# A change to a kernel

A Trainium2 kernel in raw Bass. Each change is traced through the code before it is run; then its result is given, and at the end why.

## The inputs

From the reference program:

~~~python
D_MODEL = 1024
BATCH = 1
SEQ = 512
DEPTH = 2
HEAD_DIM = 64
N_HEADS_A = D_MODEL // (2 * HEAD_DIM)
N_KV_GROUPS = 2
HEADS_PER_GROUP = N_HEADS_A // N_KV_GROUPS
A_WIDTH = N_HEADS_A * HEAD_DIM
KV_WIDTH = N_KV_GROUPS * HEAD_DIM
ROPE_DIM = HEAD_DIM // 4
ROPE_THETA = 500000.0
CMP_BLOCK = 32
CMP_STRIDE = 16
CMP_HIDDEN = 2 * HEAD_DIM
SEL_BLOCK = 64
SEL_TOPK = 16
WINDOW = 512
Q_CHUNK = 128
N_BRANCH = 3
CONV_WIDTH = 3
B_WIDTH = D_MODEL - A_WIDTH
P_IN = A_WIDTH + 6 * KV_WIDTH + N_BRANCH * N_HEADS_A + 3 * B_WIDTH
POOL_WINDOWS = (2, 4, 8, 16)
POOL_GROUP = D_MODEL // len(POOL_WINDOWS)
D_FF = 2816
N_EVEN = (DEPTH + 1) // 2
N_ODD = DEPTH // 2
EPS = 1e-6
NEG = -1e30
kernel_name = 'hybrid_nsa_shortconv_pool_macaron'
_drawn_inputs = setup_inputs
def setup_inputs(seed: int = 0) -> dict:
    key = jax.random.key(seed)
    ks = jax.random.split(key, 20)
    f32 = jnp.float32
    def nrm(k, shape, fan_in):
        return jax.random.normal(k, shape, f32) * (fan_in ** -0.5)
    def gain(k, shape):
        return 1.0 + 0.02 * jax.random.normal(k, shape, f32)
    x = jax.random.normal(ks[0], (BATCH, SEQ, D_MODEL), f32)
    positions = jnp.broadcast_to(jnp.arange(SEQ, dtype=jnp.int32), (BATCH, SEQ))
    return {
        'x': x,
        'positions': positions,
        'ffn_norm': gain(ks[1], (DEPTH, 2, D_MODEL)),
        'ffn_w_gate': nrm(ks[2], (DEPTH, 2, D_MODEL, D_FF), D_MODEL),
        'ffn_w_up': nrm(ks[3], (DEPTH, 2, D_MODEL, D_FF), D_MODEL),
        'ffn_w_down': nrm(ks[4], (DEPTH, 2, D_FF, D_MODEL), D_FF),
        'mix_norm': gain(ks[5], (DEPTH, D_MODEL)),
        'hyb_w_in': nrm(ks[6], (N_EVEN, D_MODEL, P_IN), D_MODEL),
        'hyb_q_norm': gain(ks[7], (N_EVEN, HEAD_DIM)),
        'hyb_k_norm': gain(ks[8], (N_EVEN, N_BRANCH, HEAD_DIM)),
        'hyb_cmp_pos': 0.02 * jax.random.normal(ks[9], (N_EVEN, 2, CMP_BLOCK, HEAD_DIM), f32),
        'hyb_cmp_w1': nrm(ks[10], (N_EVEN, 2, CMP_BLOCK * HEAD_DIM, CMP_HIDDEN), CMP_BLOCK * HEAD_DIM),
        'hyb_cmp_w2': nrm(ks[11], (N_EVEN, 2, CMP_HIDDEN, HEAD_DIM), CMP_HIDDEN),
        'hyb_conv_w': nrm(ks[12], (N_EVEN, CONV_WIDTH, B_WIDTH), CONV_WIDTH),
        'hyb_w_out': nrm(ks[13], (N_EVEN, A_WIDTH + B_WIDTH, D_MODEL), A_WIDTH + B_WIDTH),
        'pool_w': nrm(ks[14], (N_ODD, len(POOL_WINDOWS), POOL_GROUP, POOL_GROUP), POOL_GROUP),
        'pool_scale': 0.5 + 0.05 * jax.random.normal(ks[15], (N_ODD, D_MODEL), f32),
    }
def setup_inputs(seed=0):
    import zlib
    import numpy as np
    out = dict(_drawn_inputs(seed))
    spreads = {}
    factors = {'ffn_norm': 3.444,
     'hyb_q_norm': 8.0,
     'hyb_k_norm': 8.0,
     'hyb_cmp_pos': 8.0,
     'pool_scale': 8.0}
    for name, (base, spread) in spreads.items():
        noise = np.random.default_rng([zlib.crc32(name.encode()), seed]).standard_normal(out[name].shape)
        drawn = base * np.exp(spread * noise) if base else spread * noise
        out[name] = jnp.asarray(drawn.astype(out[name].dtype))
    for name, factor in factors.items():
        out[name] = (out[name] * factor).astype(out[name].dtype)
    return out
~~~

## The kernel

This version passes the check below. Parts that the changes do not touch are left out, as marked.

~~~python
from contextlib import ExitStack
import numpy as np
import concourse.bass as bass
from concourse import mybir
F32 = mybir.dt.float32
F32R = mybir.dt.float32r
BF16 = mybir.dt.bfloat16
I32 = mybir.dt.int32
ALU = mybir.AluOpType
ACT = mybir.ActivationFunctionType
AX_X = mybir.AxisListType.X
P = 128
T = 512
D = 1024
KD = D // P
# ... lines 16 to 18 left out
DH = 64
HEADS = 8
NQ = 4
NC = 31
NCP = 32
# ... lines 24 to 31 left out
FIRST, LAST = 2, KF // 2 - 1
STEPS = LAST - FIRST + 1
FORMS = 7
HALVES = STEPS - 1
TAIL_TILES = KF - 2 * HALVES
H = T // 2
WP = KD * P
# ... lines 39 to 58 left out
def u_last(ffn, d):
    return u_form(ffn, LAST, FORMS + d) + (ffn == 2 and d == KD - 1)
# ... lines 61 to 64 left out
def step_landed_by(ffn, s):
    each = 128 * len(range(FIRST + (s - FIRST) % 2, LAST + 1, 2)) + 32
# ... lines 67 to 73 left out
for ffn in range(4):
# ... lines 75 to 95 left out
STATS = ["x0", "x1", "ks", "kw", "q0", "q1", "q2", "kc", "q3", "x2", "x3", "x4", "x5"]
AUX = ["gains", "rows", "t_vs", "t_vw", "t_gates", "t_hid", "w2", "rot_kc", "t_vc"]
LAST_P = 23
ROTATED = {"ks": (0, 1), "kw": (1, 1), "q0": (0, 2), "q3": (0, 5)}
OUT_PARTS = ((0, 2), (2, 4), (4, 6), (6, 7))
R_FFN, R_MIX, R_PSC, R_CONV, R_QN, R_KN, R_POS, N_ROWS = 0, 32, 48, 56, 68, 69, 72, 104
# ... lines 102 to 132 left out
        for at, many in ((0, w), (N_BAND, counts)):
            c[:, N_CONST + at + BAND_AT[g]:N_CONST + at + BAND_AT[g] + P - 1 + w] = inside / many - (later == 0)
    return c
def circle_parts():
    out, rest = [], 2 * np.pi
    for bits in (9, 20):
        part = np.floor(rest * 2.0 ** bits) / 2.0 ** bits
# ... lines 140 to 148 left out
def build(nc, A, out):
    with ExitStack() as ctx:
        def sb(name, shape, dt=F32, where=ctx):
            return where.enter_context(nc.sbuf_tensor(name, shape, dt))
        def sem(name):
            return ctx.enter_context(nc.semaphore(name))
        consts = sb("consts", [P, N_CONST])
        ident_b = sb("ident_b", [P, P], BF16)
        ones_r = sb("ones_r", [P, P], F32R)
        mask_b = sb("mask_b", [P, P + NQ * NCP], BF16)
        cols = sb("cols", [P, N_ROWS])
        x_t = sb("x_t", [P, KD * T])
# ... lines 161 to 168 stand in the diff
        w_lo = sb("w_lo", [P, 3 * WP], F32R)
        with ExitStack() as at_sums:
            ss_parts = sb("ss_parts", [P, 2, T], F32R, at_sums)
        work = sb("work", [P, 2, T])
        scratch = sb("scratch", [P, 4, T])
        work2, sq, ss, ms = (scratch[:, i, :] for i in range(4))
        rstd = sb("rstd", [P, T])
        cos_t = sb("cos_t", [P, TE])
        sin_t = sb("sin_t", [P, TE])
        w2_raw = sb("w2_raw", [P, 2, 2, DH])
        half = sb("half", [P, 1])
        token = sb("token", [P, 80])
        sums_t, root_t, rstd_t, one_col, eps_q_col = (token[:, a:b] for a, b in ((0, 8), (8, 12), (12, 16), (16, 17), (17, 18)))
        ang, turns, step_ = sin_t[:, 0:T], cos_t[:, 0:T], raw[:, 3, KH2 * P - T:KH2 * P]
# ... lines 183 to 196 stand in the diff
                turn_lo = sb("turn_lo", [P, KD * T], F32R, turn_ctx)
            spare = sb("spare", [P, 2 * KD * T], F32, form_ctx)
        with ExitStack() as mix_ctx:
            def mb(name, shape, dt=F32):
                return sb(name, shape, dt, mix_ctx)
# ... lines 202 to 234 left out
        ps_s = ctx.enter_context(nc.psum_tensor("ps_s", [P, 4, T], F32))
        ps_y = ctx.enter_context(nc.psum_tensor("ps_y", [P, 2, T], F32))
        ps_stat = ctx.enter_context(nc.psum_tensor("ps_stat", [P, T], F32))
        ps_aux = ctx.enter_context(nc.psum_tensor("ps_aux", [P, T], F32))
# ... lines 239 to 261 left out
        x_ready = sem("x_ready")
# ... lines 263 to 271 left out
        gate_scaled = sem("gate_scaled")
# ... lines 273 to 277 left out
        aux_done = sem("aux_done")
# ... lines 279 to 342 left out
        xt_hi_ready = sem("xt_hi_ready")
# ... lines 344 to 359 left out
        part_added = sem("part_added")
# ... lines 361 to 369 left out
        def weight(w, n, first, end):
            return w[:, W_AT[n] + first:W_AT[n] + end]
# ... lines 372 to 390 left out
        def split_shapes(n):
# ... lines 392 to 398 left out
            if n in U_GROUP:
                return mix_at(U_GROUP.index(n)), lambda w: w
            return raw[:, SLOT[n], 0:BLOCKS[n] * P], lambda w: w
        def q_of(ffn, s):
            return STEPS * ffn + s - FIRST
        def turn_at(f):
# ... lines 405 to 421 stand in the diff
        def differences(c):
            return (spare[:, 2 * WP:4 * WP], pair_gu[:, :, :, :].rearrange("p a b c -> p (a b c)"))[c].rearrange(
                "p (t k c) -> p t k c", t=4, k=2)
        def tile_of(tensor, d):
            return tensor[:, bass.ds(d * T, T)]
        turned_banks = [ps_y[:, 0, :], ps_y[:, 1, :], ps_stat[:, :], ps_s[:, 3, :], ps_s[:, 1, :], ps_aux[:, :],
                        ps_y[:, 0, :], ps_y[:, 1, :]]
        squared_tokens = [work[:, 0, :], work[:, 1, :], *(scratch[:, i, :] for i in range(4)), rstd[:, :], cos_t[:, 0:T]]
# ... lines 430 to 439 left out
        def f32(ap):
            return ap.bitcast(F32)
# ... lines 442 to 458 left out
        def _(sp):
# ... lines 460 to 509 left out
            def load_last(ffn, half):
                sp.wait_ge(lo_ready, u_form(ffn, LAST - 1 + half, 6) + 1)
                w = A["ffn_w_down"][ffn // 2, ffn % 2][:, half * 4 * P:(half + 1) * 4 * P]
                each = TAIL_TILES // 2
# ... lines 514 to 590 left out
            for first, end in OUT_PARTS:
                sp.wait_ge(out_copied, end)
                sp.dma_start(out[0, :, first * P:end * P].rearrange("(q p) f -> p q f", p=P),
                             out_rows[:, :, first * P:end * P]).then_inc(out_stored, 16)
            sp.wait_ge(end_copied[1], 1)
            sp.dma_start(out[0, 2 * P:4 * P, D - P:D].rearrange("(q p) f -> p q f", p=P),
                         out_rows[:, 2:4, D - P:D]).then_inc(out_stored, 16)
            sp.wait_ge(out_stored, 16 * (len(OUT_PARTS) + 2))
        @block.tensor
        def _(pe):
            mm = nc.tensor.matmul
            def three(bank, hi, lo, x_hi, x_lo, first, last, **kw):
                mm(bank, hi, x_hi, start=first, stop=False, **kw)
                mm(bank, hi, x_lo, start=False, stop=False, **kw)
                return mm(bank, lo, x_hi, start=False, stop=last, **kw)
            def stat(index, weights, source, cols_=T):
                at_least(pe, ms_ready, index)
                mm(ps_stat[:, 0:cols_], weights, source, start=True, stop=True).then_inc(stat_done, 1)
            def total_stat(version):
# ... lines 610 to 612 left out
                mm(ps_stat[:, :], ones_r[:, :], ss_parts[:, 1, :], start=False, stop=True).then_inc(stat_done, 1)
            def high_first(bank, n, tiles, x_hi, x_lo, k0, first):
                pe.wait_ge(hi_ready, n + 1)
                for k in tiles:
                    hi = weight(w_hi, n, k * P, (k + 1) * P)
# ... lines 618 to 620 left out
                for k in tiles:
                    mm(bank, weight(w_lo, n, k * P, (k + 1) * P), tile_of(x_hi, k0 + k), start=False, stop=False)
            def first_unit():
                for place, k in enumerate(FIRST_ORDER):
                    if place == 2:
                        turn_x(NQ - 1, range(4, KD - 1))
                        for q in range(NQ):
                            turn_x(q, (KD - 1,))
                    hi, lo = (weight(w, 0, k * P, (k + 1) * P) for w in (w_hi, w_lo))
# ... lines 630 to 643 stand in the diff
                    if midway and k == midway[0]:
                        midway[1]()
# ... lines 646 to 652 stand in the diff
                for u in range(4):
                    n, f = U_FFN[ffn] + 4 * i + u, 2 * i + u // 2
                    at_least(pe, up_scaled if u % 2 else gate_scaled, 4 * ffn + f - 1)
                    fresh = peeled and u == 0
                    if peeled and version == 0:
# ... lines 658 to 660 left out
                        if u >= 2:
                            pe.wait_ge(x_ready, COPY_ORDER.index(4 if u == 2 else 3) + 1)
                    if peeled and version == 5 and u < 2:
                        if u == 0:
# ... lines 665 to 671 stand in the diff
                            spread_rstd()
                            turn_rows()
            def first_pair(n):
# ... lines 675 to 682 stand in the diff
                        block_of(m, k)
                for m in range(2):
                    for k in range(KD // 2, KD):
                        if m == 0:
                            pe.wait_ge(xg_lo_ready, KD * XG_OF[5] + k + 1)
                        last_mm = block_of(m, k)
                    last_mm.then_inc(unit_done, 1)
            def spread_rstd():
                pe.wait_ge(const_landed, 16)
                pe.wait_ge(diag_ready, 1)
                for q in range(NQ):
                    last_mm = mm(ps_stat[:, q * P:(q + 1) * P], ones, work2[:, q * P:(q + 1) * P], start=True, stop=True)
                last_mm.then_inc(stat_done, 1)
            def turn_rows():
                pe.wait_ge(rows_landed, 16 * 8)
                pe.wait_ge(x_ready, COPY_ORDER.index(5) + 1)
                nc.tensor.transpose(ps_aux[:, 0:N_ROWS], rows[:, :], ident[0:N_ROWS, 0:N_ROWS]).then_inc(aux_done, 1)
            def leave(d):
                pe.wait_ge(x_ready, KD * 6 + d + 1)
                at_least(pe, out_copied, d - 3)
                for q in range(NQ):
                    t = nc.tensor.transpose(ps_s[:, d % 4, q * P:(q + 1) * P], x_t[:, d * T + q * P:d * T + (q + 1) * P],
                                            ident)
                t.then_inc(out_turned, 1)
            def leave_last():
                for h in range(2):
                    pe.wait_ge(x_ready, KD * 7 + h)
                    pe.wait_ge(out_copied, 4 + h)
                    for q in range(2):
                        at = (KD - 1) * T + (2 * h + q) * P
                        t = nc.tensor.transpose(ps_s[:, 3 - 3 * h, q * P:(q + 1) * P], x_t[:, at:at + P], ident)
# ... lines 714 to 720 stand in the diff
                return mm(bank, token_lo, w_h, start=False, stop=k == 1)
            def mix_group(g):
                pe.wait_ge(lo_ready, U_GROUP[g] + 1)
                pe.wait_ge(xg_lo_ready, KD * XG_OF[4] + 2 * g + 2)
                for b in range(NQ):
                    for k in range(2):
                        last_mm = mix(g, b, k)
                last_mm.then_inc(unit_done, 1)
# ... lines 729 to 735 stand in the diff
                    pe.wait_ge(last_folded, q)
                elif m == 1:
# ... lines 738 to 749 left out
                    pe.wait_ge(xt_lo_ready, 2 * ffn + 2)
                pe.wait_ge(lo_ready, n + 1)
# ... lines 752 to 764 stand in the diff
                r, c = h // 2, ffn
                if r == 0:
# ... lines 767 to 769 left out
                for i in range(2):
                    n = u_half(ffn, h, i)
                    if h:
                        pe.wait_ge(part_added, 4 * HALVES * c + 4 * (h - 1) + 2 * i + 2)
                    pe.wait_ge(lo_ready, n + 1)
                    for e in range(2):
                        for k in range(4):
                            at, f = (2 * k + e) * P, turn_at(4 * r + k)
                            last_mm = three(half_bank(2 * i + e), weight(w_hi, n, at, at + P), weight(w_lo, n, at, at + P),
                                            turn_hi[:, f:f + T], turn_lo[:, f:f + T], k == 0, k == 3)
                    last_mm.then_inc(unit_done, 1)
            def last_round(ffn, version_out):
                c = ffn
                def blocks(d, tiles):
# ... lines 784 to 802 stand in the diff
                        leave(KD - 3)
                        leave(KD - 2)
# ... lines 805 to 808 left out
                    if ffn == 3:
                        leave(d - 2)
# ... lines 811 to 823 left out
            nc.tensor.transpose(ps_aux[:, 0:R_MIX], rows[0:R_MIX, :], ident[0:R_MIX, 0:R_MIX]).then_inc(aux_done, 1)
            def turn_x(q, tiles):
                pe.wait_ge(x_landed[NQ * (tiles[0] // 4) + q], 16)
                for d in tiles:
                    if d == 5 and q == 0:
                        pe.wait_ge(aux_free, 1)
                    if d >= 6 and q == 0:
                        pe.wait_ge(x_ready, COPY_ORDER.index(d - 6) + 1)
# ... lines 832 to 842 left out
            def aux_start(name, i=0):
                pe.wait_ge(aux_free, AUX.index(name) + i)
# ... lines 845 to 854 left out
            def gates():
                pe.wait_ge(proj_scaled, 3)
                pe.wait_ge(gate_w_ready, 1)
                for k in range(KD):
                    group = slice(k % 4 * 32, k % 4 * 32 + 32)
                    last_mm = mm(ps_s[group, 2, :], gate_w[:, k, :], tile_of(x_t, k), start=k < 4, stop=k >= 4)
                last_mm.then_inc(gates_done, 1)
            def turn_gates():
                aux_start("t_gates")
                pe.wait_ge(proj_scaled, 7)
                for q in range(NQ):
                    last_mm = mm(ps_aux[:, q * 24:(q + 1) * 24], vt[:, q * P:(q + 1) * P], select, start=True, stop=True)
                last_mm.then_inc(aux_done, 1)
            def compress():
# ... lines 869 to 872 left out
                for h in range(2):
                    for k in range(KD):
                        for c in range(2):
                            at = c * 2 * T + (h * KD + k) * 2 * NCP
                            last_mm = mm(ps_s[c * DH:(c + 1) * DH, 3, 0:P], qf[:, at:at + 2 * NCP], w1_raw[:, c, h, k * P:(k + 1) * P],
# ... lines 878 to 896 left out
            def project_four(b, i, extra=None, fresh=False):
                for u in range(4):
                    project(U_LOOP + 4 * b + u, i, 8 + 4 * b + u,
                            midway=(5, lambda: head_stat("q3" if b else "q0", sq[:, :], i)) if u == 1 else
# ... lines 901 to 912 left out
            for c in range(2):
                last_mm = mm(ps_aux[:, c * 2 * NCP:(c + 1) * 2 * NCP], w2_raw[:, c, :, :].rearrange("p g d -> p (g d)"),
# ... lines 915 to 1029 left out
            def from_attention(d):
                n = U_OUT + d
                for k in range(4):
                    last_mm = three(ps_s[:, 2 + d % 2, :], weight(w_hi, n, k * P, (k + 1) * P),
# ... lines 1034 to 1047 left out
            def token_sums():
                pe.wait_ge(token_total, 1)
                for b in range(NQ):
                    last_mm = mm(ps_aux[:, b:b + 1], ss[:, b * P:(b + 1) * P], one_col, start=True, stop=True)
                last_mm.then_inc(stat_done, 1)
            def band_product(d):
                g, bank = d // 2, band_banks[d]
# ... lines 1055 to 1062 left out
                for b in range(NQ):
                    cols_ = band(g, b)
                    last_mm = mm(bank[:, b * P:b * P + cols_.shape[1]], z_t[:, b, d * P:(d + 1) * P], cols_, start=b == 0,
# ... lines 1066 to 1092 left out
        def _(act):
            def copy(dst, src):
                return nc.scalar.copy(dst, src)
            def split(n, i=0):
                n += 4 * i
                at_least(act, unit_done, n - 2)
                if n in FORM_OF:
                    ffn, s, m = FORM_OF[n]
                    if m in MADE_AS and s == FIRST:
                        act.wait_ge(s_made, 4 * ffn + MADE_AS[m])
                    elif m in MADE_AS:
                        act.wait_ge(s_summed[s % 2], summed_by(ffn, s, MADE_AS[m]))
                    else:
                        act.wait_ge(step_landed[(s - FIRST) % 2], step_landed_by(ffn, s))
                elif n in HALF_OF:
                    act.wait_ge(half_landed, half_landed_by(*HALF_OF[n][:2]))
                elif n in LAST_OF:
                    ffn, d = LAST_OF[n]
                    act.wait_ge(step_landed[(LAST - 1 + d // 4 - FIRST) % 2], last_landed_by(ffn, d))
                elif n in U_GROUP:
                    act.wait_ge(mix_landed, 16 * 4)
                else:
                    act.wait_ge(raw_landed[SLOT[n]], landed_by(n))
                source, shaped = split_shapes(n)
                copy(shaped(weight(w_hi, n, 0, BLOCKS[n] * P)), source).then_inc(hi_ready, 1)
            def negate(ffn, s):
                act.wait_ge(step_landed[(s - FIRST) % 2], step_landed_by(ffn, s))
                a21 = quarter_row(s, 1, 0)
                nc.scalar.activation(a21, a21, ACT.Copy, scale=-1.0).then_inc(negated, 1)
                act.wait_ge(lo_ready, u_form(ffn, s - 1, 3) + 1)
                if s - 1 == FIRST:
                    act.wait_ge(s_made, 4 * ffn + 3)
# ... lines 1125 to 1138 stand in the diff
                act.wait_ge(ss_step, KD * (version + 1))
                copy(ss_parts[:, 0, :], ss[:, :]).then_inc(ss_hi_ready, 1)
            def root(name, width, cols_=T, i=0):
                index = STATS.index(name) + i
                act.wait_ge(stat_done, index + 1)
                at_least(act, root_ready, index)
                query = name[0] == "q"
                nc.scalar.activation(ms[:, 0:cols_], ps_stat[:, 0:cols_], ACT.Sqrt, scale=1.0 if query else 1.0 / width,
                                     bias=eps_q_col if query else eps_col[:, :]).then_inc(ms_ready, 1)
            def scale_x(ffn, c, gain):
                x = x_t[:, :].rearrange("p (h k c) -> p h k c", h=2, k=4)
                for h in range(2):
                    for k in range(2):
                        at = gain + 4 * h + 2 * c + k
                        last = nc.scalar.activation(scaled_x(c)[:, h, k, :], x[:, h, 2 * c + k, :], ACT.Copy,
                                                    scale=cols[:, at:at + 1])
# ... lines 1155 to 1161 stand in the diff
                    act.wait_ge(gate_scaled, f + u + 1)
                    nc.scalar.activation(work[:, u % 2, :], work[:, u % 2, :], ACT.Silu).then_inc(silu_ready, 1)
                def high(u):
                    act.wait_ge(a_ready, f + u + 1)
                    copy(tile_of(turn_hi, u), work[:, u % 2, :]).then_inc(act_hi_ready, 1)
# ... lines 1167 to 1204 left out
            def last_high(ffn):
                act.wait_ge(a_ready, 4 * ffn + 4)
                copy(tile_of(turn_hi, 3), work[:, 1, :]).then_inc(act_hi_ready, 1)
# ... lines 1208 to 1210 left out
            def pair_high(ffn, s):
                at = turn_at(2 * s)
                act.wait_ge(pair_product, q_of(ffn, s) + 1)
                copy(turn_hi[:, at:at + 2 * T], work[:, :, :].rearrange("p a t -> p (a t)")).then_inc(turn_hi_ready, 1)
            def snapshot(ffn, s, m):
# ... lines 1216 to 1218 left out
                copy(kept(m), form_banks(m).rearrange("p j (l c) -> p j l c", l=2)).then_inc(snapped, 1)
            def step(ffn, s):
# ... lines 1221 to 1240 left out
                    split(n + 10)
                if ffn == 0 and s == LAST - 2:
# ... lines 1243 to 1250 stand in the diff
                        split(u_last(ffn, d) + 3)
                    if ffn < 3:
                        take_x(version_out, d, gain, d % 2)
            def square_tokens(h, q):
                act.wait_ge(x_landed[NQ * h + q], 16)
                at = NQ * h + q
                nc.scalar.activation(squared_tokens[at], x_in[:, q, h * T:(h + 1) * T], ACT.Square,
                                     accum_out=sums_t[:, at:at + 1]).then_inc(token_sq, 1)
            def first_high(d):
                if d == 0:
# ... lines 1261 to 1267 stand in the diff
                    square_tokens(1, q)
                act.wait_ge(ss_step, KD)
                nc.scalar.activation(root_t, root_t, ACT.Sqrt, scale=1.0 / D, bias=eps_col[:, :]).then_inc(ms_ready, 1)
            def run_ffn(ffn, version, version_out, gain):
# ... lines 1272 to 1297 left out
            def rope_tables():
                act.wait_ge(const_landed, 16)
                copy(ones_r[:, :], ones)
                copy(ident_b[:, :], ident).then_inc(consts_cast, 1)
                copy(mask_b[:, :], consts[:, C_MASK:C_CMASK + NQ * NCP]).then_inc(consts_cast, 1)
# ... lines 1303 to 1309 left out
            act.dma_start(rows[R_FFN:R_MIX, :], A["ffn_norm"].rearrange("l h (k p) -> (l h k) p", p=P)).then_inc(gains_landed, 16)
# ... lines 1311 to 1410 left out
            def exps(j, s):
# ... lines 1412 to 1415 left out
                for g in range(2):
                    last = nc.scalar.activation(prob_of(s)[:, g * T:g * T + width], ps_s[:, 2 * (s % 2) + g, 0:width],
# ... lines 1418 to 1426 left out
            def take_probs(j, s):
# ... lines 1428 to 1431 left out
                copy(turned(pair % 2)[:, 0, 0:c + 1, c % 2, :],
                     ps_y[:, 0, 0:(c + 1) * P].rearrange("p (k q) -> p k q", q=P)).then_inc(pt_by_act, 1)
            def split_output(j, half_of):
                act.wait_ge(pv_done, 4 * j + half_of + 3)
                at = j * T + half_of * 2 * P
                copy(o_hi[:, at:at + 2 * P], ps_aux[:, half_of * 2 * P:(half_of + 1) * 2 * P]).then_inc(o_hi_ready, 1)
# ... lines 1438 to 1462 left out
            for d in range(KD):
                split(U_OUT + d + 2)
                take_x(2, d, R_FFN + 8)
            run_ffn(1, 2, 3, R_FFN + 16)
            run_ffn(2, 3, 4, R_MIX + KD)
            def scale_tokens(half, b):
                nc.scalar.activation(z_t[:, b, half * T:(half + 1) * T], z_banks[half][b], ACT.Copy,
# ... lines 1470 to 1476 stand in the diff
            nc.scalar.preload_act_table(ACT.Sqrt)
            split(U_GROUP[2])
            split(U_GROUP[3])
# ... lines 1480 to 1486 stand in the diff
            for b in (0, 2):
                scale_tokens(0, b)
# ... lines 1489 to 1497 left out
            copy(out_rows[:, 0:2, D - P:D], ps_s[:, 3, 0:2 * P].rearrange("p (q f) -> p q f", q=2)).then_inc(end_copied[0], 1)
            act.wait_ge(end_copied[0], 1)
            act.dma_start(out[0, 0:2 * P, D - P:D].rearrange("(q p) f -> p q f", p=P),
                          out_rows[:, 0:2, D - P:D]).then_inc(out_stored, 16)
        @block.vector
        def _(dve):
            tt = nc.vector.tensor_tensor
            stt = nc.vector.scalar_tensor_tensor
# ... lines 1506 to 1511 left out
            def split(n, i=0):
                n += 4 * i
                dve.wait_ge(hi_ready, n + 1)
                source, shaped = split_shapes(n)
                tt(shaped(weight(w_lo, n, 0, BLOCKS[n] * P)), source, shaped(f32(weight(w_hi, n, 0, BLOCKS[n] * P))),
                   ALU.subtract).then_inc(lo_ready, 1)
# ... lines 1518 to 1520 left out
            def invert(name, dst, cols_=T, i=0):
                if name[0] != "x":
                    at_least(dve, gained, head_tiles(name) - 1 + i)
                dve.wait_ge(ms_ready, STATS.index(name) + i + 1)
# ... lines 1525 to 1531 stand in the diff
                nc.vector.tensor_copy(out_rows[:, :, d * P:(d + 1) * P],
                                      ps_s[:, d % 4, :].rearrange("p (q f) -> p q f", q=NQ)).then_inc(out_copied, 1)
            def x_forms(ffn, c):
# ... lines 1535 to 1538 left out
                x, t = scaled_x(c), differences(c)
                b11, b12, b21, b22 = x[:, 0, :, H:T], x[:, 0, :, 0:H], x[:, 1, :, H:T], x[:, 1, :, 0:H]
                tt(t[:, 0, :, :], b11, b12, ALU.subtract).then_inc(t_step, 1)
                tt(t[:, 2, :, :], b22, b12, ALU.subtract)
                dve.wait_ge(t_step, 2 * i + 1)
                stt(t[:, 1, :, :], t[:, 0, :, :], -1.0, b22, ALU.mult, ALU.subtract).then_inc(t_step, 1)
                dve.wait_ge(t_step, 2 * i + 2)
# ... lines 1546 to 1552 stand in the diff
                dve.wait_ge(lo_ready, U_FFN[ffn] + 8)
                stt(s1, quarter_row(FIRST, 1, 0), -1.0, quarter_row(FIRST, 1, 1), ALU.mult, ALU.subtract).then_inc(s_made, 1)
            def sum_3(ffn):
# ... lines 1556 to 1558 left out
            def sum_2(ffn):
# ... lines 1560 to 1562 left out
                tt(a11, a11, s1, ALU.add).then_inc(s_made, 1)
            def sum_4(ffn):
# ... lines 1565 to 1567 left out
                tt(a12, a12, quarter_row(FIRST, 0, 0), ALU.add).then_inc(s_made, 1)
            def first_pairs(ffn, version):
                n, f = U_FFN[ffn], 4 * ffn
# ... lines 1571 to 1577 stand in the diff
                        dve.wait_ge(a_ready, f + u)
                    tt(work2[:, :], plain_bank(u, 1), rstd[:, :], ALU.mult).then_inc(up_scaled, 1)
                def product_of(u):
                    a = work[:, u % 2, :]
# ... lines 1582 to 1584 left out
                def low_of(u):
                    dve.wait_ge(act_hi_ready, f + u + 1)
                    tt(tile_of(turn_lo, u), work[:, u % 2, :], f32(tile_of(turn_hi, u)), ALU.subtract).then_inc(act_lo_ready, 1)
                if version == 0:
# ... lines 1589 to 1591 left out
                    x_forms(ffn, 0)
                    dve.wait_ge(stat_done, 1)
                    nc.vector.tensor_copy(rstd[:, :], ps_stat[:, :]).then_inc(root_ready, 1)
# ... lines 1595 to 1600 stand in the diff
                    sum_squares()
                    split(n + 3)
                    sums_low(version)
                    split(n + 4)
                    invert("x5", rstd[:, :])
# ... lines 1606 to 1610 left out
                else:
# ... lines 1612 to 1616 left out
                    invert(f"x{version}", rstd[:, :])
                    split(n + 4)
                    gate_of(0)
# ... lines 1620 to 1628 stand in the diff
                    x_forms_low(ffn, 0)
                    up_of(1)
                    low_of(0)
# ... lines 1632 to 1702 left out
            def product(q):
# ... lines 1704 to 1706 left out
                tt(work[:, :, :], pair_gu[:, 0, :, :], pair_gu[:, 1, :, :], ALU.mult).then_inc(pair_product, 1)
            def pair_low(ffn, s):
                at = turn_at(2 * s)
# ... lines 1710 to 1712 left out
            def add_half(ffn, h, i):
                before = 4 * HALVES * ffn + KD * (h // 2 - 1) + h % 2 * 4 + 2 * i
                dve.wait_ge(unit_done, u_half(ffn, h, i) + 1)
                if h > 1:
                    dve.wait_ge(part_added, before + 2)
                for e in range(2):
                    x = tile_of(x_t, h % 2 * 4 + 2 * i + e)
                    stt(x, half_bank(2 * i + e), 0.5, x, ALU.mult, ALU.add).then_inc(part_added, 1)
            def step(ffn, s):
# ... lines 1722 to 1730 left out
                tt(c11, c11, rstd_of(H, 2), ALU.mult).then_inc(pair_scaled, 1)
# ... lines 1732 to 1741 left out
                left = pair_gu[:, :, :, 0:H]
                tt(left, left, rstd_of(0, 2, 2), ALU.mult).then_inc(pair_scaled, 1)
                scale_last(ffn, s)
                if s < LAST:
                    product(q)
                    add_half(ffn, s - FIRST, 0)
# ... lines 1748 to 1755 stand in the diff
                    if ffn == 3 and d == KD - 1:
                        leave(KD - 3)
                        leave(KD - 2)
# ... lines 1759 to 1761 left out
                    if ffn < 3:
                        xg_low(version_out, d, gain)
                    elif 1 < d < KD - 1:
                        leave(d - 2)
            def add_last(ffn, d):
                dve.wait_ge(unit_done, u_last(ffn, d) + 1)
                dve.wait_ge(part_added, 4 * HALVES * (ffn + 1) - KD + d + 1)
                parts = 2 if ffn == 3 and d == KD - 1 else 1
# ... lines 1770 to 1776 stand in the diff
                                      ps_s[:, 0, 0:2 * P].rearrange("p (q f) -> p q f", q=2)).then_inc(end_copied[1], 1)
            def copy_x(d):
                dve.wait_ge(x_turned, d + 1)
# ... lines 1780 to 1786 stand in the diff
                    copy_x(d)
                dve.wait_ge(token_sq, 2 * NQ)
                tt(root_t, sums_t[:, 0:NQ], sums_t[:, NQ:2 * NQ], ALU.add).then_inc(ss_step, KD)
# ... lines 1790 to 1792 left out
                for q in range(NQ):
                    last = ts(work2[:, q * P:(q + 1) * P], ident, rstd_t[:, q:q + 1], None, ALU.mult)
                last.then_inc(diag_ready, 1)
            def positions():
                dve.wait_ge(aux_done, AUX.index("rows") + 1)
                nc.vector.tensor_copy(cols[:, R_MIX:N_ROWS], ps_aux[:, R_MIX:N_ROWS]).then_inc(aux_free, 1)
            def angles():
                dve.wait_ge(const_landed, 16)
                dve.wait_ge(pos_landed, 16)
                nc.vector.tensor_copy(pos_f[:, :], pos_i[:, :]).then_inc(pos_ready, 1)
                dve.wait_ge(pos_ready, 1)
                ts(ang, pos_f[:, :], freq, None, ALU.mult).then_inc(angle_ready, 1)
                dve.wait_ge(angle_ready, 1)
            def sum_squares():
# ... lines 1807 to 1810 left out
                tt(ss[:, :], sq_tiles[:, 0, :], sq_tiles[:, 1, :], ALU.add).then_inc(ss_step, KD)
# ... lines 1812 to 1820 left out
            dve.wait_ge(aux_done, 1)
            nc.vector.tensor_copy(cols[:, 0:R_MIX], ps_aux[:, 0:R_MIX]).then_inc(aux_free, 1)
# ... lines 1823 to 1832 left out
            def scaled(n, p, dst, src_rows=slice(0, P), i=0):
                dve.wait_ge(unit_done, n + 1 + 4 * i)
                bank = ps_y[:, 0, :] if p == LAST_P else ps_s[:, p % 4, :]
# ... lines 1836 to 2231 left out
~~~

## The check

Each version is built for the chip and then run in the instruction-level simulator with its race detector on. The run must end, and the outputs must be finite and agree with the reference within bounds. A version can fail by a data race, a semaphore race, a deadlock, NaN or inf, wrong values, a read of memory that it has not written, or a refusal by the build. The simulator fills memory that was never written with NaN and refuses most reads of bytes that still belong to an earlier tile. The race detector takes semaphore waits and drains, with what follows from them, as order. Queue order serves between TensorE's matmuls and transposes, except in the row-tile case below; on another engine it does not order a compute instruction's write after an earlier compute instruction's read, whatever the distance. It also counts as data races, when nothing orders them, two engines on one PSUM bank and 32-partition quadrant, reads included; two matmuls from different row tiles of one tiling mode into one bank and quadrant; and two Pool instructions in which different Q7 cores both read or both write the same 16 partitions, the cores being counted from each operand's start partition. A wait on an engine's compute instruction covers its earlier compute instructions. Most reads of SBUF or PSUM bytes last written under another tensor's name are refused, padding included.

## Change 1, to the kernel above

~~~diff
--- before.py
+++ after.py
@@ -161,8 +161,7 @@
         with ExitStack() as before_output:
             xg = sb("xg", [P, 2 * KD * T], F32R, before_output)
         out_rows = sb("out_rows", [P, NQ, D])
-        behind_output = sb("behind_output", [P, KD * T])
-        out_flat = out_rows[:, :, :].rearrange("p q d -> p (q d)")
+        sb("behind_output", [P, KD * T])
         xg_hi, xg_lo = xg[:, 0:KD * T], xg[:, KD * T:2 * KD * T]
         raw = sb("raw", [P, 4, KH2 * P])
         w_hi = sb("w_hi", [P, 3 * WP], F32R)
@@ -183,14 +182,13 @@
         eps_col = sb("eps_col", [P, 1])
         with ExitStack() as once:
             x_in = sb("x_in", [P, NQ, D], F32, once)
-            sb("before_rows", [P, 4 * WP], F32, once)
+            sb("before_rows", [P, 7 * WP - P], F32, once)
             rows = sb("rows", [N_ROWS, P], F32, once)
             pos_i = sb("pos_i", [P, T], I32, once)
             pos_f = sb("pos_f", [P, T], F32, once)
         with ExitStack() as form_ctx:
             raw_b = sb("raw_b", [P, 4 * WP], F32, form_ctx)
             xt = sb("xt", [P, 2 * 4 * 4 * H], F32R, form_ctx)
-            xt_hi, xt_lo = xt[:, 0:4 * 4 * H], xt[:, 4 * 4 * H:2 * 4 * 4 * H]
             pair_gu = sb("pair_gu", [P, 2, 2, T], F32, form_ctx)
             with ExitStack() as turn_ctx:
                 turn_hi = sb("turn_hi", [P, KD * T], F32R, turn_ctx)
@@ -405,17 +403,28 @@
             return f % KD * T
         def half_bank(d):
             return (ps_y[:, 0, :], ps_y[:, 1, :], ps_stat[:, :], ps_aux[:, :])[d % 4]
-        def quarters_of_x(tensor):
-            return tensor[:, :].rearrange("p (t k c) -> p t k c", t=4, k=4)
         def parts_of(ap):
             return ap[:, :].rearrange("p (l c) -> p l c", l=2)
         def form_banks(m):
             return ps_s[:, 2:4, :] if m in (1, 3, 5) else ps_s[:, 0:2, :]
         def plain_bank(f, up):
-            return ps_y[:, f % 2, :] if up and f >= 2 else ps_s[:, 2 * up + f % 2, :]
+            if f >= 2:
+                return ps_y[:, f - 2, :] if up else (ps_stat[:, :], ps_aux[:, :])[f - 2]
+            return ps_s[:, 2 * up + f, :]
+        def last_bank(d):
+            return ps_aux[:, :] if d == 2 else ps_y[:, d % 2, :]
         def kept(m):
-            rows = behind_output[:, 0:4 * T] if m == 2 else out_flat[:, 0:4 * T]
-            return rows.rearrange("p (j l c) -> p j l c", j=2, l=2)[:, :, :, 0:H]
+            rows = out_rows[:, :, :].rearrange("p q d -> p (q d)").rearrange("p (k h l c) -> p k h l c", k=4, h=2, l=2)
+            return rows[:, 2:4, 0, :, :] if m == 2 else rows[:, 0:2, 0, :, :]
+        FLAT = 1
+        def x_tile(part, d, version=0):
+            if version == FLAT:
+                return tile_of((xg_hi, xg_lo)[part], d)
+            return xg[:, bass.ds(d * 2 * T, 2 * T)].rearrange("p (h l c) -> p h l c", h=2, l=2)[:, :, part, :]
+        def like(version, ap):
+            return ap if version == FLAT else parts_of(ap)
+        def quarters_of_x(part):
+            return xt[:, :].rearrange("p (t k l c) -> p t k l c", t=4, k=4, l=2)[:, :, :, part, :]
         def scaled_x(c):
             return (pair_gu[:, :, :, :].rearrange("p a b c -> p (a b c)"), spare[:, 6 * WP:8 * WP])[c].rearrange(
                 "p (h k c) -> p h k c", h=2, k=2)
@@ -630,14 +639,14 @@
                     pe.wait_ge(xg_hi_ready, place + 1)
                     if place == 0:
                         pe.wait_ge(hi_ready, 1)
-                    mm(ps_s[:, 0, :], hi, tile_of(xg_hi, k), start=place == 0, stop=False)
+                    mm(parts_of(ps_s[:, 0, :]), hi, x_tile(0, k), start=place == 0, stop=False)
                     pe.wait_ge(xg_lo_ready, place + 1)
-                    mm(ps_s[:, 0, :], hi, tile_of(xg_lo, k), start=False, stop=False)
+                    mm(parts_of(ps_s[:, 0, :]), hi, x_tile(1, k), start=False, stop=False)
                     if place == 0:
                         pe.wait_ge(lo_ready, 1)
-                    last_mm = mm(ps_s[:, 0, :], lo, tile_of(xg_hi, k), start=False, stop=place == KD - 1)
+                    last_mm = mm(parts_of(ps_s[:, 0, :]), lo, x_tile(0, k), start=False, stop=place == KD - 1)
                 last_mm.then_inc(unit_done, 1)
-            def unit(n, i, bank, x_hi, x_lo, k0=0, first=True, last=True, version=None, midway=None):
+            def unit(n, i, bank, x_hi, x_lo, k0=0, first=True, last=True, version=None, midway=None, of_tile=tile_of):
                 n += 4 * i
                 pe.wait_ge(lo_ready, n + 1)
                 for k in range(BLOCKS[n]):
@@ -646,7 +655,7 @@
                     if version is not None:
                         pe.wait_ge(xg_lo_ready, KD * XG_OF[version] + k + 1)
                     last_mm = three(bank, weight(w_hi, n, k * P, (k + 1) * P), weight(w_lo, n, k * P, (k + 1) * P),
-                                    tile_of(x_hi, k0 + k), tile_of(x_lo, k0 + k),
+                                    of_tile(x_hi, k0 + k), of_tile(x_lo, k0 + k),
                                     first and k == 0, last and k == BLOCKS[n] - 1)
                 last_mm.then_inc(unit_done, 1)
             def up(ffn, version, i, peeled):
@@ -665,7 +674,7 @@
                             first_pair(n)
                         continue
                     stat_unit, stat_place = (2, 6) if version == 5 else (1, 4)
-                    unit(n, 0, plain_bank(f, u % 2), xg_hi, xg_lo, version=version if fresh else None,
+                    unit(n, 0, parts_of(plain_bank(f, u % 2)), 0, 1, version=version if fresh else None, of_tile=x_tile,
                          midway=(stat_place, lambda: total_stat(version)) if peeled and u == stat_unit and version else None)
                     if peeled and version == 0:
                         if u == 2:
@@ -675,8 +684,8 @@
                 pe.wait_ge(lo_ready, n + 2)
                 pe.wait_ge(x_ready, KD * 5 + 2)
                 def block_of(m, k):
-                    return three(ps_s[:, 2 * m, :], weight(w_hi, n + m, k * P, (k + 1) * P),
-                                 weight(w_lo, n + m, k * P, (k + 1) * P), tile_of(xg_hi, k), tile_of(xg_lo, k), k == 0, k == KD - 1)
+                    return three(parts_of(ps_s[:, 2 * m, :]), weight(w_hi, n + m, k * P, (k + 1) * P),
+                                 weight(w_lo, n + m, k * P, (k + 1) * P), x_tile(0, k), x_tile(1, k), k == 0, k == KD - 1)
                 for k in range(KD // 2):
                     pe.wait_ge(xg_lo_ready, KD * XG_OF[5] + k + 1)
                     for m in range(2):
@@ -714,7 +723,7 @@
                     t.then_inc(end_turned, 1)
             def mix(g, b, k):
                 n, bank = U_GROUP[g], z_banks[g // 2][b][:, g % 2 * 2 * P:(g % 2 + 1) * 2 * P]
-                token_hi, token_lo = (x[:, (2 * g + k) * T + b * P:(2 * g + k) * T + (b + 1) * P] for x in (xg_hi, xg_lo))
+                token_hi, token_lo = (x_tile(part, 2 * g + k)[:, b // 2, b % 2 * P:(b % 2 + 1) * P] for part in range(2))
                 w_h, w_l = (weight(w, n, k * 2 * P, (k + 1) * 2 * P) for w in (w_hi, w_lo))
                 mm(bank, token_hi, w_h, start=k == 0, stop=False)
                 mm(bank, token_hi, w_l, start=False, stop=False)
@@ -729,7 +738,7 @@
             def form(ffn, s, m):
                 q, n = q_of(ffn, s), u_form(ffn, s, m)
                 if m == 0 and s == FIRST:
-                    pe.wait_ge(gate_scaled, 4 * ffn + 4)
+                    pe.wait_ge(gate_scaled, 4 * ffn + 2)
                 elif m == 1 and s == FIRST:
                     pe.wait_ge(up_scaled, 4 * ffn + 2)
                 elif m == 0:
@@ -752,13 +761,13 @@
                 for j in range(2):
                     bank = form_banks(m)[:, j, :]
                     for k in range(4):
-                        x_at = (k + 4 * (m > 0)) * T + (0 if m == 5 else H)
-                        t_at = ({2: 1, 4: 2, 6: 3}.get(m, 0) * 4 + k) * H
-                        x_both = parts_of(xg)[:, :, x_at:x_at + H] if m in (0, 1, 5) else parts_of(xt)[:, :, t_at:t_at + H]
+                        x_at = 2 * T * (k + 4 * (m > 0)) + (0 if m == 5 else T)
+                        t_at = ({2: 1, 4: 2, 6: 3}.get(m, 0) * 4 + k) * T
+                        x_both = xg[:, x_at:x_at + T] if m in (0, 1, 5) else xt[:, t_at:t_at + T]
                         at = (4 * j + k) * P
-                        mm(parts_of(bank), weight(w_hi, n, at, at + P), x_both, start=m in (0, 1, 3) and k == 0, stop=False,
+                        mm(bank, weight(w_hi, n, at, at + P), x_both, start=m in (0, 1, 3) and k == 0, stop=False,
                            skip_group_check=True)
-                        last_mm = mm(bank[:, H:T], weight(w_lo, n, at, at + P), x_both[:, 0, :], start=False, stop=k == 3,
+                        last_mm = mm(bank[:, H:T], weight(w_lo, n, at, at + P), x_both[:, 0:H], start=False, stop=k == 3,
                                      skip_group_check=True)
                 last_mm.then_inc(unit_done, 1)
             def half_round(ffn, h):
@@ -784,19 +793,21 @@
                     n = u_last(ffn, d)
                     for k in tiles:
                         f = turn_at(2 * HALVES + k)
-                        last_mm = three(ps_y[:, d % 2, :], weight(w_hi, n, k * P, (k + 1) * P), weight(w_lo, n, k * P, (k + 1) * P),
+                        last_mm = three(last_bank(d), weight(w_hi, n, k * P, (k + 1) * P), weight(w_lo, n, k * P, (k + 1) * P),
                                         turn_hi[:, f:f + T], turn_lo[:, f:f + T], k == 0, k == TAIL_TILES - 1)
                     return last_mm
                 pe.wait_ge(turn_lo_ready, q_of(ffn, LAST))
-                for d in range(2):
-                    pe.wait_ge(part_added, 4 * HALVES * (c + 1) - 2)
+                for d in range(3):
+                    pe.wait_ge(part_added, 4 * HALVES * (c + 1) - (2 if d < 2 else 0))
                     pe.wait_ge(lo_ready, u_last(ffn, d) + 1)
                     blocks(d, range(TAIL_TILES - 2))
                 pe.wait_ge(turn_lo_ready, q_of(ffn, LAST) + 1)
-                for d in range(2):
+                for d in range(3):
                     blocks(d, range(TAIL_TILES - 2, TAIL_TILES)).then_inc(unit_done, 1)
-                for d in range(2, KD):
-                    pe.wait_ge(x_ready, KD * version_out + d - 1)
+                    if ffn == 3 and d == 2:
+                        leave(0)
+                for d in range(3, KD):
+                    pe.wait_ge(x_ready, KD * version_out + (2 if d == 4 else d - 1))
                     pe.wait_ge(lo_ready, u_last(ffn, d) + 1)
                     if ffn == 3 and d == KD - 1:
                         blocks(d, range(TAIL_TILES // 2))
@@ -1125,14 +1136,14 @@
                 else:
                     act.wait_ge(s_summed[(s - 1) % 2], summed_by(ffn, s - 1, 3))
                 nc.scalar.activation(s1, quarter_row(s, 1, 1), ACT.Copy, scale=-1.0).then_inc(negated, 1)
-            def xg_high(d, gain):
-                nc.scalar.activation(tile_of(xg_hi, d), tile_of(x_t, d), ACT.Copy,
+            def xg_high(version, d, gain):
+                nc.scalar.activation(x_tile(0, d, version), like(version, tile_of(x_t, d)), ACT.Copy,
                                      scale=cols[:, bass.ds(gain + d, 1)]).then_inc(xg_hi_ready, 1)
             def take_x(version, d, gain, odd=None):
                 at_least(act, ss_step, KD * version + d - 1)
                 act.wait_ge(x_ready, KD * version + d + 1)
                 if gain is not None:
-                    xg_high(d, gain)
+                    xg_high(version, d, gain)
                 nc.scalar.activation(square_of(d % 2 if odd is None else odd), tile_of(x_t, d),
                                      ACT.Square).then_inc(sq_ready, 1)
             def sums_high(version):
@@ -1155,7 +1166,9 @@
                 last.then_inc(x_scaled, 1)
             def x_forms_high(ffn, c):
                 act.wait_ge(t_made, 2 * ffn + c + 1)
-                copy(quarters_of_x(xt_hi)[:, :, 2 * c:2 * c + 2, :], differences(c)).then_inc(xt_hi_ready, 1)
+                if ffn == 0:
+                    act.wait_ge(aux_done, AUX.index("rows") + 1)
+                copy(quarters_of_x(0)[:, :, 2 * c:2 * c + 2, :], differences(c)).then_inc(xt_hi_ready, 1)
             def first_pairs(ffn):
                 n, f = U_FFN[ffn], 4 * ffn
                 def silu(u):
@@ -1243,8 +1256,8 @@
                     rope_tables()
                     nc.scalar.preload_act_table(ACT.Silu)
             def last_round(ffn, version_out, gain):
+                split(u_last(ffn, 2))
                 pair_of_silu(q_of(ffn, LAST))
-                split(u_last(ffn, 2))
                 pair_high(ffn, LAST)
                 for d in range(KD if ffn != 2 else KD - 2):
                     if d < KD - 1 and u_last(ffn, d) + 3 < U_END:
@@ -1261,7 +1274,7 @@
                     act.wait_ge(x_ready, 1)
                 else:
                     act.wait_ge(x_turned, d + 1)
-                nc.scalar.activation(tile_of(xg_hi, d), turned_banks[d] if d else tile_of(x_t, 0), ACT.Copy,
+                nc.scalar.activation(x_tile(0, d), parts_of(turned_banks[d] if d else tile_of(x_t, 0)), ACT.Copy,
                                      scale=cols[:, R_FFN + d:R_FFN + d + 1]).then_inc(xg_hi_ready, 1)
             def first_root():
                 for q in range(1, NQ):
@@ -1470,7 +1483,7 @@
                                      scale=rstd_t[:, b:b + 1]).then_inc(z_by_act, 1)
             def pooled(d):
                 act.wait_ge(x_ready, KD * 5 + d + 1)
-                xg_high(d, R_FFN + 24)
+                xg_high(5, d, R_FFN + 24)
                 nc.scalar.activation(sq_tiles[:, d, :], tile_of(x_t, d), ACT.Square).then_inc(sq_ready, 1)
             split(U_GROUP[1])
             take_x(4, KD - 2, R_MIX + KD)
@@ -1480,7 +1493,7 @@
             act.wait_ge(ss_step, KD * 4 + KD - 2)
             act.wait_ge(x_ready, KD * 4 + KD)
             nc.scalar.activation(square_of(KD - 1), tile_of(x_t, KD - 1), ACT.Square).then_inc(sq_ready, 1)
-            xg_high(KD - 1, R_MIX + KD)
+            xg_high(4, KD - 1, R_MIX + KD)
             act.wait_ge(stat_done, STATS.index("x4") + 1)
             nc.scalar.activation(root_t, ps_aux[:, 0:NQ], ACT.Sqrt, scale=1.0 / D, bias=eps_col[:, :]).then_inc(ms_ready, 1)
             act.wait_ge(root_ready, STATS.index("x4") + 1)
@@ -1525,7 +1538,7 @@
                 nc.vector.reciprocal(dst, ms[:, 0:cols_]).then_inc(root_ready, 1)
             def xg_low(version, d, gain):
                 dve.wait_ge(xg_hi_ready, KD * XG_OF[version] + d + 1)
-                stt(tile_of(xg_lo, d), tile_of(x_t, d), cols[:, bass.ds(gain + d, 1)], f32(tile_of(xg_hi, d)),
+                stt(x_tile(1, d, version), like(version, tile_of(x_t, d)), cols[:, bass.ds(gain + d, 1)], f32(x_tile(0, d, version)),
                     ALU.mult, ALU.subtract).then_inc(xg_lo_ready, 1)
             def leave(d):
                 dve.wait_ge(out_turned, d + 1)
@@ -1546,7 +1559,7 @@
                 tt(t[:, 3, :, :], b21, t[:, 1, :, :], ALU.add).then_inc(t_made, 1)
             def x_forms_low(ffn, c):
                 dve.wait_ge(xt_hi_ready, 2 * ffn + c + 1)
-                tt(quarters_of_x(xt_lo)[:, :, 2 * c:2 * c + 2, :], differences(c), f32(quarters_of_x(xt_hi)[:, :, 2 * c:2 * c + 2, :]),
+                tt(quarters_of_x(1)[:, :, 2 * c:2 * c + 2, :], differences(c), f32(quarters_of_x(0)[:, :, 2 * c:2 * c + 2, :]),
                    ALU.subtract).then_inc(xt_lo_ready, 1)
             def sum_1(ffn):
                 dve.wait_ge(step_landed[0], step_landed_by(ffn, FIRST))
@@ -1571,7 +1584,7 @@
                 def gate_of(u):
                     dve.wait_ge(unit_done, n + 2 * u + 1)
                     dve.wait_ge(root_ready, STATS.index(f"x{version}") + 1)
-                    tt(work[:, u % 2, :], ps_s[:, u % 2, :], rstd[:, :], ALU.mult).then_inc(gate_scaled, 1)
+                    tt(work[:, u % 2, :], plain_bank(u, 0), rstd[:, :], ALU.mult).then_inc(gate_scaled, 1)
                 def up_of(u):
                     dve.wait_ge(unit_done, n + 2 * u + 2)
                     if u:
@@ -1595,6 +1608,8 @@
                     gate_of(0)
                     up_of(0)
                     split(n + 4)
+                    positions()
+                    angles()
                     x_forms(ffn, 1)
                     split(n + 5)
                 elif version == 5:
@@ -1620,9 +1635,6 @@
                     up_of(0)
                     split(n + 5)
                 product_of(0)
-                if ffn == 0:
-                    positions()
-                    angles()
                 if ffn in (0, 3):
                     split(n + 6)
                     gate_of(1)
@@ -1748,8 +1760,8 @@
                     pair_low(ffn, s)
                     split(n + 10)
             def last_round(ffn, version_out, gain):
+                split(u_last(ffn, 2))
                 product(q_of(ffn, LAST))
-                split(u_last(ffn, 2))
                 pair_low(ffn, LAST)
                 for d in range(KD if ffn != 2 else KD - 2):
                     n = u_last(ffn, d)
@@ -1770,7 +1782,7 @@
                 for h in range(parts):
                     each = T // parts
                     x = x_t[:, d * T + h * each:d * T + (h + 1) * each]
-                    stt(x, ps_y[:, d % 2, h * each:(h + 1) * each], 0.5, x, ALU.mult, ALU.add).then_inc(x_ready, 1)
+                    stt(x, last_bank(d)[:, h * each:(h + 1) * each], 0.5, x, ALU.mult, ALU.add).then_inc(x_ready, 1)
             def end_low():
                 dve.wait_ge(end_turned, 2)
                 nc.vector.tensor_copy(out_rows[:, 2:4, D - P:D],
@@ -1780,7 +1792,7 @@
                 nc.vector.tensor_copy(tile_of(x_t, d), turned_banks[d]).then_inc(x_ready, 1)
             def first_low(d):
                 dve.wait_ge(xg_hi_ready, FIRST_ORDER.index(d) + 1)
-                stt(tile_of(xg_lo, d), turned_banks[d] if d else tile_of(x_t, 0), cols[:, R_FFN + d:R_FFN + d + 1], f32(tile_of(xg_hi, d)),
+                stt(x_tile(1, d), parts_of(turned_banks[d] if d else tile_of(x_t, 0)), cols[:, R_FFN + d:R_FFN + d + 1], f32(x_tile(0, d)),
                     ALU.mult, ALU.subtract).then_inc(xg_lo_ready, 1)
             def first_rstd():
                 for d in COPY_ORDER[2:]:
~~~

### Trace

1. Hunks in order.
- Allocation: `behind_output` loses its handle and `out_flat` goes. `before_rows` grows to `7 * WP - P`, and `xt_hi`/`xt_lo` go.
- Helpers: `plain_bank` puts gates 2 and 3 in `ps_stat` and `ps_aux`. `last_bank(2)` is `ps_aux`. `kept` lies wholly in `out_rows`. `x_tile` interleaves hi and lo by token half, with version 1 flat, and `quarters_of_x` does the same in `xt`.
- PE: `first_unit`, `unit`, `first_pair`, `mix` and `form` use the new layout. Form 0 waits for `gate_scaled` 4·ffn+2. `last_round` opens with three d.
- ACT: `xg_high` takes a version, `x_forms_high` waits for `aux_done`, and `split(u_last(ffn, 2))` moves up.
- DVE: the same layouts and the same split move. `positions()` and `angles()` move before `x_forms(ffn, 1)`.

2. Layout of the shared region, in words from its start, WP=1024. `x_in` is 0..4WP, `before_rows` 4WP..11WP-128, `rows` 11WP-128..11WP, `pos_i` 11WP..11WP+512, `pos_f` up to 12WP. `raw_b` is 0..4WP and `xt` 4WP..12WP, so `once` stays below `pair_gu`. In `xt`, quarter (t,k) starts at 4WP+(4t+k)·512. `rows` therefore lies in t=3, k=1, lo part. `pos_i` is t=3, k=2 and `pos_f` is t=3, k=3.

3. Can `xt` overwrite `rows` before PE reads it? That part is written by `x_forms_low(0, 0)`, after `xt_hi_ready` 1. ACT now issues that behind `act.wait_ge(aux_done, AUX.index("rows") + 1)`, value 2, raised by `turn_rows`. Ordered.

4. Can `xt` overwrite the positions? k=2 and 3 belong to c=1. The hi copy waits for `t_made` 2, from `x_forms(0, 1)`, which DVE issues after `angles()`. Since a wait on a compute instruction covers that engine's earlier compute ones, the reads of `pos_i` and `pos_f` are covered. The moved calls are what makes this safe.

5. Does the earlier `positions()` close a cycle? DVE waits for `aux_done` 2 after `up_of(0)` and `split(n + 4)`. PE raises it after unit u=2, right behind `spread_rstd()`, whose `stat_done` DVE has already met for `gate_of(0)`. `turn_rows` needs DMA data and `x_ready` of tile 5, an early copy. ACT's new wait follows `t_made` 1. Its place among ACT's splits is left out, and `t_made` 1 itself follows DVE work that needs those early splits. No cycle in the printed lines.

6. Layout of `xg`. Tile d occupies 1024 words as (h, l, c), 256 each. `x_tile(part, d)` has shape [128, 2, 256], and `parts_of` gives banks and `x_t` the same shape. In `form`, `x_at = 2T·tile + T` selects [hi | lo] of tokens 256..511, and offset 0 serves m=5. The hi product fills both bank halves and `x_both[:, 0:H]` is hi for the lo weights, added in H:T. For `xt`, t_at = (4t+k)·512 agrees with `"p (t k l c)"`. `mix` with b=3 takes h=1, columns 128..255, which are tokens 384..511. Values agree.

7. Operand shapes. `quarters_of_x(...)[:, :, 2c:2c+2, :]` has steps 2048, 512, 1 with counts 4, 2, 256, three free dims. The Trainium skill's scalar-operand page calls the tensor-tensor layout three 3-D patterns, and its SBUF page takes partitions separately from dim 0. It fits.

8. Is `kept` disjoint from live `xg`? `rows[:, 0:2, 0]` and `[:, 2:4, 0]` are tiles 0..3 at h=0, hi and lo. Forms 0, 1 and 5 read tiles 0..3 at h=1, tiles 4..7 at h=1 and tiles 4..7 at h=0. No form reads the kept bytes. The plain units do, but they precede the form units on PE whose completion a snapshot needs. Shape stays [128, 2, 2, 256] against the bank view.

9. The next writers over `kept`. ACT's `xg_high` waits for `x_ready` of the last round, behind DVE's earlier reads. DVE's `xg_low` waits for ACT's `xg_hi_ready`, closing its own write-after-read. In ffn 3, `leave(0)` on DVE writes q=2,3 over kept(2). The chain is DVE `x_ready`, PE `out_turned`, DVE wait, so this is ordered too. Every xg tile is rewritten under its own name before a read.

10. The flat version. `take_x(1, ...)` and `xg_low(1, ...)` store at d·T, the layout `tile_of(xg_hi, k)` expects. All forms of ffn 0 are complete before `x_ready` of version 1. Projection calls are left out; versions 2 to 5 write interleaved, and the printed `mix`, `first_pair` and `unit` read interleaved.

11. Gate 2 in `ps_stat`. PE waits for `gate_scaled` 4·ffn+1. `gate_of(0)` follows ACT's root read through `ms_ready` and `invert`, or DVE's own copy at version 0. Gate 3 in `ps_aux` waits for +2; `gate_of(1)` is behind `positions()`, so the rows copy is finished. `last_bank(2)` of the previous ffn was read before the xg values the fresh unit waits for.

12. Do half rounds overwrite gates 2 and 3? The r=0 rounds read turn tiles 0..3. Their r=0 waits are left out; tile 3 of `turn_lo` comes from `low_of(3)`, behind `gate_of(2)` and `gate_of(3)` on DVE. Form 0 uses `ps_s` banks 0,1, whose last readers are now `gate_of(0)` and `gate_of(1)`: 4·ffn+2 is the exact count. Form 1 keeps `up_scaled` +2.

13. Last round banks. d=0,1 use ps_y 0,1 after full-2 additions; d=2 uses `ps_aux` after the full count, since `half_bank(3)` is `ps_aux`. Then d=3 waits 2 (frees d=1), d=4 waits 2 (needs 1), d=5 waits 4 (frees d=3), d=6 waits 5, d=7 waits 6. `add_last` reads `last_bank(d)`. `leave(0)` follows the d=2 blocks and loses no turn.

14. Weight slots. ACT's `split(u_last(ffn, 2))` waits for `unit_done` u_last(0), so the last form has left its slot. PE's forms do not need the silu of pair LAST. Its data comes through `load_last` half 0, gated by `lo_ready` of LAST-1. PE's early d=2 blocks need this split, now ahead of `product` on DVE and silu on ACT. Three slots hold d=0,1,2, and split 3 waits for unit d=0, after `pair_high`. The second addition of the last half is left out, but its issue in `last_round` is not among the printed lines. No cycle appears.

15. Later `ps_aux` users after ffn 0: PE has waited for `x_ready` +6, beyond the read of d=2.

16. Weighing. No fault was found. The riskiest new access is `xt` over `rows` and positions, closed by the `aux_done` wait and by `angles()` standing before `x_forms(ffn, 1)`. The remaining doubt is in unprinted users of `xg` and unprinted wait order. The forecast is a pass.

Verdict before the run: it passes the check (chance of passing: 80 in 100).

### Result

The version passed the check. It also gave the right result on a Trainium2 chip.

## Why change 1 passed

A near version read memory that it had not written, or went out of bounds:

~~~text
RuntimeError: Attempt to read data for sbuf tensor pos_i (id: 31) accessed memory that's potentially conflicting with
  - xt (line 152, 
~~~

From that version to this one:

~~~diff
--- before.py
+++ after.py
@@ -183,5 +183,5 @@
         with ExitStack() as once:
             x_in = sb("x_in", [P, NQ, D], F32, once)
-            sb("before_rows", [P, 4 * WP], F32, once)
+            sb("before_rows", [P, 7 * WP - P], F32, once)
             rows = sb("rows", [N_ROWS, P], F32, once)
             pos_i = sb("pos_i", [P, T], I32, once)
@@ -808,5 +808,5 @@
                         leave(0)
                 for d in range(3, KD):
-                    pe.wait_ge(x_ready, KD * version_out + d - (1 if d > 4 else 2))
+                    pe.wait_ge(x_ready, KD * version_out + (2 if d == 4 else d - 1))
                     pe.wait_ge(lo_ready, u_last(ffn, d) + 1)
                     if ffn == 3 and d == KD - 1:
@@ -1609,4 +1609,6 @@
                     up_of(0)
                     split(n + 4)
+                    positions()
+                    angles()
                     x_forms(ffn, 1)
                     split(n + 5)
@@ -1634,7 +1636,4 @@
                     split(n + 5)
                 product_of(0)
-                if ffn == 0:
-                    positions()
-                    angles()
                 if ffn in (0, 3):
                     split(n + 6)
~~~

The easiest place to break is `xt` lying over the one-time buffers. With `before_rows` at `7 * WP - P`, `rows` falls in the lo part of quarter t=3, k=1, `pos_i` in t=3, k=2 and `pos_f` in t=3, k=3. Both position buffers are then touched only by the c=1 half of `xt`. Its first write, the hi copy, waits for `t_made` 2 from `x_forms(ffn, 1)`, which DVE issues after `angles()`. The c=0 low write over `rows` stands behind ACT's wait `aux_done, AUX.index("rows") + 1`.

In the near version `before_rows` was `4 * WP`. `pos_i` then began 128 words into quarter t=2, k=0 and ran 128 words into k=1. The c=0 hi copy writes the first and the last 128 of those words, and the c=0 low write the 256 between them. That copy waited for `t_made` 1 and `aux_done` 2, neither of which covers the read of `pos_i`. `angles()` also came only after `x_forms(ffn, 1)` and `product_of(0)`.

The message names the pair: a read of `pos_i` in conflict with `xt`. The likely read is `tensor_copy(pos_f[:, :], pos_i[:, :])`. The rule that decides is the check's refusal of bytes that have passed to another tensor. The diff also raises the last round's `x_ready` wait for d=3 from 1 to 2, so that the addition of d=1 has left `ps_y` bank 1. That is a separate matter from the message. None of the three edits was run alone.

The trace in hindsight. Steps 2 to 4 decided it: the word offsets, then the `aux_done` wait for `rows`, then `angles()` ahead of `x_forms(ffn, 1)`. Recounted, `rows` is 11136..11264, `pos_i` 11264..11776 and `pos_f` 11776..12288, with `xt` at 4096..12288. The last-round waits 2, 2, 4, 5, 6 in step 13 also hold.



Steps 5, 10, 12 and 14 leaned on left-out lines: ACT's place for the wait, the projection calls, the r=0 waits and the second half addition. The pass settles these for the checker. The result also states a right result on a chip.

To carry over. When a tensor is laid over one-time buffers and its inner layout changes, recompute which piece of it covers each old buffer. Then check that the first write of that piece waits, directly or through another engine, for the buffer's last read or for a later compute instruction of the engine that made that read.
